# Reordered seven-product half-matrix multiplication in the FFN up-projections, with one output block summed in PSUM

A Trainium2 kernel in Tile, reviewed for correctness before it was run.

## The reference

~~~python
import jax, jax.numpy as jnp
from jax import lax
import numpy as np
D_MODEL = 1024
BATCH = 1
SEQ = 512
DEPTH = 1
CTX_LEN = 256
GRID_W = 64
N_SUB = 3
N_MOD = 3 * N_SUB
FFN_HIDDEN = 2816
GLA_HEADS = 4
GLA_DK = 128
GLA_DV = 256
GLA_KEY = GLA_HEADS * GLA_DK
GLA_VAL = GLA_HEADS * GLA_DV
GLA_RANK = 16
GLA_TAU = 16.0
GLA_CHUNK = 64
LRU_WIDTH = 1024
LRU_BLOCKS = 8
LRU_BW = LRU_WIDTH // LRU_BLOCKS
LRU_C = 8.0
CONV_K = 4
EPS = 1e-6
IN_SIZES = (GLA_KEY, GLA_KEY, GLA_VAL, GLA_VAL, GLA_RANK, GLA_RANK,
            LRU_WIDTH, LRU_WIDTH, D_MODEL, D_MODEL)
IN_WIDTH = 2 * GLA_KEY + 2 * GLA_VAL + 2 * GLA_RANK + 2 * LRU_WIDTH + 2 * D_MODEL
kernel_name = "hybrid_gla_rglru_macaron_prefix_block"
def rmsnorm(x, w):
    xf = x.astype(jnp.float32)
    y = xf * lax.rsqrt(jnp.mean(xf * xf, axis=-1, keepdims=True) + EPS)
    return (y * w.astype(jnp.float32)).astype(x.dtype)
def modulate(h, w, shift, scale):
    return rmsnorm(h, w) * (1.0 + scale) + shift
def swiglu(u, wi, wo):
    gate, up = jnp.split(u @ wi, 2, axis=-1)
    return (jax.nn.silu(gate) * up) @ wo
def ffn_half(t, m, s, nw, wi, wo):
    u = modulate(t, nw, m[3 * s], m[3 * s + 1])
    return t + 0.5 * m[3 * s + 2] * swiglu(u, wi, wo)
def flip(t):
    return jnp.flip(t, axis=1)
def dwconv_centred(t, w, b):
    L = t.shape[1]
    left = CONV_K // 2
    tp = jnp.pad(t, ((0, 0), (left, CONV_K - 1 - left), (0, 0)))
    out = b
    for j in range(CONV_K):
        out = out + tp[:, j:j + L] * w[j]
    return out
def gla_chunk(q, k, v, log_a, s0, strict):
    Bn, T, H, DK = q.shape
    DV = v.shape[-1]
    n = T // GLA_CHUNK
    q = q.reshape(Bn, n, GLA_CHUNK, H, DK)
    k = k.reshape(Bn, n, GLA_CHUNK, H, DK)
    v = v.reshape(Bn, n, GLA_CHUNK, H, DV)
    b = jnp.cumsum(log_a.reshape(Bn, n, GLA_CHUNK, H, DK), axis=2)
    b_last = b[:, :, -1:]
    q_dec = q * jnp.exp(b)
    k_inv = k * jnp.exp(-b)
    k_end = k * jnp.exp(b_last - b)
    scores = jnp.einsum('bnihd,bnjhd->bnhij', q_dec, k_inv)
    mask = jnp.tril(jnp.ones((GLA_CHUNK, GLA_CHUNK), dtype=bool), -1 if strict else 0)
    scores = jnp.where(mask, scores, 0.0)
    o_intra = jnp.einsum('bnhij,bnjhe->bnihe', scores, v)
    def step(s, inp):
        qd, ke, vv, bl = inp
        o = jnp.einsum('bihd,bhde->bihe', qd, s)
        s = s * jnp.exp(bl)[..., None] + jnp.einsum('bjhd,bjhe->bhde', ke, vv)
        return s, o
    xs = (jnp.moveaxis(q_dec, 1, 0), jnp.moveaxis(k_end, 1, 0),
          jnp.moveaxis(v, 1, 0), jnp.moveaxis(b_last[:, :, 0], 1, 0))
    s_fin, o_inter = lax.scan(step, s0, xs)
    o = o_intra + jnp.moveaxis(o_inter, 0, 1)
    return o.reshape(Bn, T, H, DV), s_fin
def rglru_scan(xc, w_r, b_r, w_i, b_i, lam, h0):
    Bn, T, W = xc.shape
    xb = xc.reshape(Bn, T, LRU_BLOCKS, LRU_BW)
    r = jax.nn.sigmoid(jnp.einsum('btnc,ncd->btnd', xb, w_r).reshape(Bn, T, W) + b_r)
    i = jax.nn.sigmoid(jnp.einsum('btnc,ncd->btnd', xb, w_i).reshape(Bn, T, W) + b_i)
    log_a = -LRU_C * r * jax.nn.softplus(-lam)
    a = jnp.exp(log_a)
    u = jnp.sqrt(-jnp.expm1(2.0 * log_a)) * (i * xc)
    def combine(e1, e2):
        a1, b1 = e1
        a2, b2 = e2
        return a1 * a2, a2 * b1 + b2
    a_cum, h_zero = lax.associative_scan(combine, (a, u), axis=1)
    h = a_cum * h0[:, None] + h_zero
    return h, h[:, -1]
def token_mixer(proj, conv_fn, init, lp, need_out):
    (fup, fb, gnorm_w, conv_w, conv_b, lru_wr, lru_br, lru_wi, lru_bi, lru_lam,
     w_out_gla, w_out_lru, w_o) = lp
    dt = proj.dtype
    split_idx = [int(s) for s in np.cumsum(IN_SIZES)[:-1]]
    q, k, v, g, fd_f, fd_b, xl, yl, ga, gb = jnp.split(proj, split_idx, axis=-1)
    Bn, T, _ = proj.shape
    f32 = jnp.float32
    def heads(t, d):
        return t.astype(f32).reshape(Bn, T, GLA_HEADS, d)
    qh = heads(q, GLA_DK) * (GLA_DK ** -0.5)
    kh = heads(k, GLA_DK)
    vh = heads(v, GLA_DV)
    la_f = heads(jax.nn.log_sigmoid(fd_f @ fup[0] + fb[0]), GLA_DK) / GLA_TAU
    la_b = heads(jax.nn.log_sigmoid(fd_b @ fup[1] + fb[1]), GLA_DK) / GLA_TAU
    s_f0, s_b0, h_f0, h_b0 = init
    o_f, s_f = gla_chunk(qh, kh, vh, la_f, s_f0, False)
    o_b, s_b = gla_chunk(flip(qh), flip(kh), flip(vh), flip(la_b), s_b0, True)
    xc = conv_fn(xl, conv_w, conv_b).astype(f32)
    hf, h_f = rglru_scan(xc, lru_wr[0], lru_br[0], lru_wi[0], lru_bi[0], lru_lam[0], h_f0)
    hb, h_b = rglru_scan(flip(xc), lru_wr[1], lru_br[1], lru_wi[1], lru_bi[1], lru_lam[1], h_b0)
    states = (s_f, s_b, h_f, h_b)
    if not need_out:
        return None, states
    o = o_f + flip(o_b)
    o = rmsnorm(o, gnorm_w) * jax.nn.silu(heads(g, GLA_DV))
    y_gla = o.reshape(Bn, T, GLA_VAL).astype(dt) @ w_out_gla
    y_lru = ((hf + flip(hb)).astype(dt) * jax.nn.gelu(yl)) @ w_out_lru
    merged = jax.nn.sigmoid(ga) * y_gla + jax.nn.sigmoid(gb) * y_lru
    return merged @ w_o, states
def setup_inputs(seed: int = 0) -> dict:
    key = jax.random.key(seed)
    ks = jax.random.split(key, 32)
    nrm = jax.random.normal
    D = D_MODEL
    p = (jax.random.uniform(ks[25], (DEPTH, 2, LRU_WIDTH), minval=0.9, maxval=0.999)) ** (1.0 / LRU_C)
    return {
        "x": nrm(ks[0], (BATCH, SEQ, D)),
        "c": nrm(ks[1], (BATCH, D)),
        "ctx": nrm(ks[2], (BATCH, CTX_LEN, D)),
        "c_ctx": nrm(ks[3], (D,)),
        "w_ada": nrm(ks[4], (DEPTH, D, N_MOD * D)) * (0.5 * D ** -0.5),
        "b_ada": nrm(ks[5], (DEPTH, N_MOD * D)) * 0.02,
        "norm_w": 1.0 + 0.05 * nrm(ks[6], (DEPTH, N_SUB, D)),
        "ffn1_wi": nrm(ks[7], (DEPTH, D, 2 * FFN_HIDDEN)) * D ** -0.5,
        "ffn1_wo": nrm(ks[8], (DEPTH, FFN_HIDDEN, D)) * FFN_HIDDEN ** -0.5,
        "ffn2_wi": nrm(ks[9], (DEPTH, D, 2 * FFN_HIDDEN)) * D ** -0.5,
        "ffn2_wo": nrm(ks[10], (DEPTH, FFN_HIDDEN, D)) * FFN_HIDDEN ** -0.5,
        "w_in": nrm(ks[11], (DEPTH, D, IN_WIDTH)) * D ** -0.5,
        "gla_fup": nrm(ks[12], (DEPTH, 2, GLA_RANK, GLA_KEY)) * GLA_RANK ** -0.5,
        "gla_fb": nrm(ks[13], (DEPTH, 2, GLA_KEY)) * 0.1,
        "gla_norm_w": 1.0 + 0.05 * nrm(ks[14], (DEPTH, GLA_DV)),
        "conv_w": nrm(ks[15], (DEPTH, CONV_K, LRU_WIDTH)) * CONV_K ** -0.5,
        "conv_b": nrm(ks[16], (DEPTH, LRU_WIDTH)) * 0.02,
        "lru_wr": nrm(ks[17], (DEPTH, 2, LRU_BLOCKS, LRU_BW, LRU_BW)) * LRU_BW ** -0.5,
        "lru_br": nrm(ks[18], (DEPTH, 2, LRU_WIDTH)) * 0.02,
        "lru_wi": nrm(ks[19], (DEPTH, 2, LRU_BLOCKS, LRU_BW, LRU_BW)) * LRU_BW ** -0.5,
        "lru_bi": nrm(ks[20], (DEPTH, 2, LRU_WIDTH)) * 0.02,
        "lru_lam": jnp.log(p) - jnp.log1p(-p),
        "w_out_gla": nrm(ks[21], (DEPTH, GLA_VAL, D)) * GLA_VAL ** -0.5,
        "w_out_lru": nrm(ks[22], (DEPTH, LRU_WIDTH, D)) * LRU_WIDTH ** -0.5,
        "w_o": nrm(ks[23], (DEPTH, D, D)) * D ** -0.5,
        "final_norm_w": 1.0 + 0.05 * nrm(ks[24], (D,)),
    }
def reference(x, c, ctx, c_ctx, w_ada, b_ada, norm_w, ffn1_wi, ffn1_wo, ffn2_wi, ffn2_wo,
              w_in, gla_fup, gla_fb, gla_norm_w, conv_w, conv_b, lru_wr, lru_br, lru_wi,
              lru_bi, lru_lam, w_out_gla, w_out_lru, w_o, final_norm_w):
    Bn, T, _ = x.shape
    rows = T // GRID_W
    def lat_conv(t, w, b):
        return dwconv_centred(t.reshape(Bn * rows, GRID_W, t.shape[-1]), w, b).reshape(Bn, T, t.shape[-1])
    f32 = jnp.float32
    zero_init = (jnp.zeros((Bn, GLA_HEADS, GLA_DK, GLA_DV), f32),
                 jnp.zeros((Bn, GLA_HEADS, GLA_DK, GLA_DV), f32),
                 jnp.zeros((Bn, LRU_WIDTH), f32),
                 jnp.zeros((Bn, LRU_WIDTH), f32))
    h, hc = x, ctx
    for l in range(DEPTH):
        last = l == DEPTH - 1
        mod = (jax.nn.silu(c) @ w_ada[l] + b_ada[l]).reshape(Bn, N_MOD, 1, D_MODEL)
        mod_c = (jax.nn.silu(c_ctx) @ w_ada[l] + b_ada[l]).reshape(N_MOD, D_MODEL)
        lat_m = [mod[:, j] for j in range(N_MOD)]
        ctx_m = [mod_c[j] for j in range(N_MOD)]
        lp = (gla_fup[l], gla_fb[l], gla_norm_w[l], conv_w[l], conv_b[l], lru_wr[l], lru_br[l],
              lru_wi[l], lru_bi[l], lru_lam[l], w_out_gla[l], w_out_lru[l], w_o[l])
        h = ffn_half(h, lat_m, 0, norm_w[l, 0], ffn1_wi[l], ffn1_wo[l])
        hc = ffn_half(hc, ctx_m, 0, norm_w[l, 0], ffn1_wi[l], ffn1_wo[l])
        uc = modulate(hc, norm_w[l, 1], ctx_m[3], ctx_m[4]) @ w_in[l]
        yc, ctx_states = token_mixer(uc, dwconv_centred, zero_init, lp, not last)
        u = modulate(h, norm_w[l, 1], lat_m[3], lat_m[4]) @ w_in[l]
        y, _ = token_mixer(u, lat_conv, ctx_states, lp, True)
        h = h + lat_m[5] * y
        h = ffn_half(h, lat_m, 2, norm_w[l, 2], ffn2_wi[l], ffn2_wo[l])
        if not last:
            hc = hc + ctx_m[5] * yc
            hc = ffn_half(hc, ctx_m, 2, norm_w[l, 2], ffn2_wi[l], ffn2_wo[l])
    return rmsnorm(h, final_norm_w)
_drawn_inputs = setup_inputs
def setup_inputs(seed=0):
    import zlib
    import numpy as np
    out = dict(_drawn_inputs(seed))
    spreads = {}
    factors = {'gla_fup': 3.137,
     'gla_fb': 8.0,
     'gla_norm_w': 8.0,
     'lru_br': 64.0,
     'lru_bi': 37.34,
     'conv_b': 3.064}
    for name, (base, spread) in spreads.items():
        noise = np.random.default_rng([zlib.crc32(name.encode()), seed]).standard_normal(out[name].shape)
        drawn = base * np.exp(spread * noise) if base else spread * noise
        out[name] = __import__('jax').numpy.asarray(drawn.astype(out[name].dtype))
    for name, factor in factors.items():
        out[name] = (out[name] * factor).astype(out[name].dtype)
    return out
~~~

## The kernel before

This version passed the check below.

Parts that the change does not touch are left out, as marked.

~~~python
from contextlib import ExitStack, contextmanager
from itertools import chain, cycle
import concourse.bass as bass
import concourse.tile as tile
from concourse import mybir
from concourse.masks import make_identity
from concourse._compat import with_exitstack
F32 = mybir.dt.float32
F32R = mybir.dt.float32r
I32 = mybir.dt.int32
AF = mybir.ActivationFunctionType
ALU = mybir.AluOpType
AX = mybir.AxisListType
PSUM = bass.MemoryType.PSUM
ORDERED = (mybir.EngineType.PE, mybir.EngineType.Activation, mybir.EngineType.DVE)
P = 128
D = 1024
KT = D // P
SEQ = 512
CTX = 256
TOK = SEQ + CTX
HID = 2816
HM = HID // P
HEADS = 4
DK = 128
DV = 256
CH = 64
TAU = 16.0
EPS = 1e-6
O_Q, O_K, O_V, O_G, O_FD, O_XL, O_YL, O_GA, O_GB = 0, 512, 1024, 2048, 3072, 3104, 4128, 5152, 6176
class Block:
    def __init__(self, ctx, tc, a):
        self.tc, self.nc, self.a = tc, tc.nc, a
        pool = lambda name, bufs=1, **k: ctx.enter_context(tc.tile_pool(name=name, bufs=bufs, **k))
        self.const = pool("const")
        self.pers = pool("pers")
        self.banks = ctx.enter_context(ExitStack())
        self.pending = []
        self.items = []
# ... lines 40 to 44 left out
    def psum(self, pairs):
        self.banks.close()
        self.pairs = pairs
        pool = lambda n: self.banks.enter_context(self.tc.tile_pool(name=self.n("ps"), bufs=n, space=PSUM, reuse_waits="tile"))
# ... lines 49 to 51 left out
    def big(self):
        return self.ps.tile([P, 1024], F32, tag="mm", name=self.n("mm"))
    def small(self):
        return self.pss.tile([P, 512], F32, tag="sm", name=self.n("sm"))
# ... lines 56 to 70 left out
    def in_order(self):
# ... lines 72 to 75 left out
        for i in traced[n:]:
            e = i.engine
            if e in ORDERED:
                if e in last:
                    self.tc.add_manual_dep(i, last[e], mybir.DependencyInfo(mybir.DependencyClass.NoSync, mybir.DependencyReason.DATA),
                                           reason="in_order")
                last[e] = i.name
    def load_raw(self, parts, kts):
        out = []
        for k in range(0, kts, 4):
            n = min(4, kts - k)
            pool, bufs = next(self.raw_pools)
            raw = pool.tile([P, 4, 256], F32, tag="raw", name=self.n("raw"), bufs=bufs)
            at = 0
            for w, r0, c0, w_cols in parts:
                src = w[r0 + k * P : r0 + (k + n) * P, c0 : c0 + w_cols].rearrange("(kt p) n -> p kt n", p=P)
                self.nc.sync.dma_start(out=raw[:, :n, at : at + w_cols], in_=src)
                at += w_cols
            out.append(raw)
        return out
    def ring(self):
        pool, bufs = next(self.piece_pools)
        t = lambda k: pool.tile([P, 512], F32R, tag="w" + k, name=self.n("w" + k), bufs=bufs)
# ... lines 99 to 121 left out
    def fetch(self, more=0):
        if self.budget is not None:
            self.budget += more
        while self.nitem < len(self.items) and self.budget != 0:
            n, make = self.items[self.nitem]
            if n == 0:
                if not self.held:
                    return
                self.held -= 1
            elif n > self.room:
                return
            self.nitem += 1
# ... lines 134 to 145 left out
    def piece_items(self, part):
        raws = {}
        w, r0, c0, w_cols = part
        def load(k):
            if k not in raws:
                pool, bufs = next(self.raw_pools)
                raws[k] = pool.tile([P, 4, 256], F32, tag="raw", name=self.n("raw"), bufs=bufs)
# ... lines 153 to 164 left out
    def kept_item(self, parts):
        def room():
            return tuple(self.kept.tile([P, 512], F32R, tag="k" + k, name=self.n("k" + k), bufs=8) for k in "hl")
# ... lines 168 to 171 left out
    def gemm(self, jobs, segs, kts=KT, order=None, shared=False):
        nc = self.nc
        for kt in order or range(kts):
            for n, (ps, w, c0, cols) in enumerate(jobs):
                for i in range(3):
                    wk = w[kt // 2][i // 2][:, kt % 2, c0 : c0 + cols]
                    for s0, width, x in segs:
                        xs = x(kt)[(0, 1, 0)[i]]
                        dst, d0 = (ps[s0 // 512], s0 % 512) if isinstance(ps, list) else (ps, s0)
                        ins = nc.tensor.matmul(
                            dst[:cols, d0 : d0 + width], wk, xs,
                            start=(kt == 0 and i == 0 and not (shared and n)), stop=(kt == kts - 1 and i == 2),
                            skip_group_check=shared,
                        )
                        if shared and kt == 0 and i == 0:
                            if n:
                                self.after(ins, first)
                            first = ins
    def half_items(self, w, r0, c0):
        nc, st = self.nc, {}
        a = lambda k, m: st["raw"][k][:, :, m * P : (m + 1) * P]
        def sub(x, y, op=ALU.subtract):
            t = self.sp.tile([P, 4, P], F32, tag="ws", name=self.n("ws"), bufs=self.sums)
            nc.gpsimd.tensor_tensor(out=t, in0=x, in1=y, op=op)
            return t
        def make(i):
            if i == 0:
                st["raw"] = self.load_raw([(w, r0, c0, 256)], KT)
                s3 = sub(a(0, 0), a(0, 1))
                s1 = sub(a(0, 1), a(1, 1), ALU.add)
                s2 = sub(s1, a(0, 0))
                st["w"] = [a(0, 0), a(1, 0), s3, sub(a(1, 0), s2), s2, a(1, 1), s1]
            src = st["w"][i]
            h, l = (t.rearrange("p (k n) -> p k n", k=4) for t in self.ring())
            self.split(h, l, src)
            return h, l
        return [(1, lambda i=i: make(i)) for i in range(7)]
    def half_operands(self, u):
        o = lambda k, t: lambda kt: u(k, t, kt)
        v = lambda j: lambda kt: self.T[j][kt]
        self.hx = [o(0, 0), o(1, 0), v(2), o(1, 1), v(1), v(3), v(0)]
    def half_sums(self, kt, x0, x1, last=None):
        nc, T = self.nc, self.T
        V = nc.vector
        def less(out, x, b, y):
            if b is None:
                V.tensor_tensor(out=out, in0=x, in1=y, op=ALU.subtract)
# ... lines 219 to 228 left out
    def half_gemm(self, N, out, fill):
        nc = self.nc
        banks = []
        t = self.tmp.tile([P, N], F32, tag="hu", name=self.n("hu"), bufs=2)
        add = lambda o, x, y: nc.vector.tensor_tensor(out=o, in0=x, in1=y, op=ALU.add)
        for i in range(7):
            h, l = self.next_w()
            ps = self.small()[:, :N]
            banks.append(ps)
            for kt in range(4):
                xh, xl = self.hx[i](kt)
                for j in range(3):
                    nc.tensor.matmul(ps, (h, h, l)[j][:, kt, :], (xh, xl, xh)[j], start=kt == 0 and j == 0, stop=kt == 3 and j == 2)
            self.done_w()
            if i == 0:
                nc.scalar.copy(t, ps)
            elif i == 1:
                c = out(0, 0)
                add(c, t, ps)
                out(0, 0, c)
            elif i == 4:
                add(t, t, ps)
                c22, c12 = out(1, 1), out(0, 1)
                add(c22, t, banks[2])
                add(c12, t, banks[3])
            elif i == 5:
                c = out(1, 0)
                add(c, c22, ps)
                out(1, 0, c)
            elif i == 6:
                add(c12, c12, ps)
                out(0, 1, c12)
                add(c22, c22, ps)
                out(1, 1, c22)
            fill(i)
    def useg(self, s, t0=0, w=None):
# ... lines 265 to 275 left out
    def columns(self, g, parts):
# ... lines 277 to 279 left out
        rows = g.tile([n, P], F32, name=f"rows_{name}")
        cols = self.const.tile([P, n], F32, name=f"cols_{name}")
        at, out = 0, {}
        for k, ap in parts:
            nc.sync.dma_start(out=rows[at : at + ap.shape[0], :], in_=ap)
            out[k] = cols[:, at : at + ap.shape[0]]
            at += ap.shape[0]
        def turn():
            ps = self.small()
            nc.tensor.transpose(ps[:, :n], rows, self.ident[:n, :n])
            nc.vector.tensor_copy(cols, ps[:, :n])
        return out, turn
    def setup(self):
        nc, a, c = self.nc, self.a, self.const
        self.ident = c.tile([P, P], F32, name="ident")
        make_identity(nc, self.ident)
        self.ones = c.tile([P, P], F32, name="ones")
# ... lines 297 to 306 left out
        self.cs = c.tile([P, KT, 2], F32, name="cs")
        self.cs4 = c.tile([P, KT, 4], F32R, name="cs4")
        for i, k in enumerate(("c", "cc")):
            ins = nc.scalar.activation(self.cs[:, :, i], v[k], AF.Silu)
            nc.vector.tensor_copy(self.cs4[:, :, 2 * i], self.cs[:, :, i])
            nc.vector.tensor_tensor(out=self.cs4[:, :, 2 * i + 1], in0=self.cs[:, :, i],
                                    in1=self.cs4[:, :, 2 * i].bitcast(F32), op=ALU.subtract)
        self.log_exp(ins)
        self.pairs4 = c.tile([4, 2], F32, name="pairs4")
        nc.vector.tensor_tensor(out=self.pairs4, in0=self.ident[:4, 0:4:2], in1=self.ident[:4, 1:4:2], op=ALU.add)
        self.ones_r = c.tile([P, 2], F32R, name="ones_r")
        nc.vector.tensor_copy(self.ones_r, self.ones[:, 0:2])
        self.mod = c.tile([P, 9, 2, KT], F32, name="mod")
        self.amul = c.tile([P, 3, 2, KT], F32, name="amul")
# ... lines 321 to 335 left out
    def masks(self):
        nc, c = self.nc, self.const
        jm = c.tile([P, P], I32, name="jm")
# ... lines 339 to 341 left out
    def lru_scales(self):
        nc, c = self.nc, self.const
        V = nc.vector
        K = 2 * KT
        y, e, m, f, g = (c.tile([P, K], F32, name=k) for k in ("sy", "se", "sm_", "sf", "sg"))
        self.s1 = c.tile([P, K], F32, name="s1")
        self.s2 = c.tile([P, K], F32, name="s2")
        self.s1n = c.tile([P, K], F32, name="s1n")
# ... lines 350 to 361 left out
        N = 9
# ... lines 363 to 375 left out
        V.scalar_tensor_tensor(out=g, in0=f, scalar=2.0, in1=g, op0=ALU.mult, op1=ALU.add)
        V.tensor_scalar(out=self.s1, in0=g, scalar1=-8.0, scalar2=None, op0=ALU.mult)
        V.tensor_scalar(out=self.s2, in0=g, scalar1=-16.0, scalar2=None, op0=ALU.mult)
        V.tensor_scalar(out=self.s1n, in0=g, scalar1=8.0, scalar2=None, op0=ALU.mult)
    def ada_parts(self, raw, k):
        t = [self.ap.tile([P, 4, 256], F32R, tag="aw" + j, name=self.n("aw" + j), bufs=3) for j in "hl"]
        self.split(*t, raw[:, 4 * k : 4 * k + 4, :])
        return t
    def ada_first(self, w):
        nc = self.nc
        whole = not isinstance(w, list)
        n = 2 if whole else 4
        ps = self.small()
        for kt in range(KT):
            if whole:
                nc.tensor.matmul(ps[:2, :256], self.cs[:, kt, :], w[:, kt, :], start=kt == 0, stop=kt == KT - 1)
            else:
                for i in range(2):
                    nc.tensor.matmul(ps[:4, :256], self.cs4[:, kt, :], w[kt // 4][i][:, kt % 4, :],
                                     start=kt == 0 and i == 0, stop=kt == KT - 1 and i == 1)
        return ps[:n, :256]
    def ada_rows(self, ps):
        n = ps.shape[0]
        rows = self.tmp.tile([4, 256], F32, tag="arow", name=self.n("arow"), bufs=2)
        self.nc.scalar.copy(rows[:n], ps)
        return rows[:n]
    def ada_turn(self, rows):
        nc = self.nc
        ps = self.small()
        for j in range(2):
            dst, r = ps[:, 2 * j : 2 * j + 2], rows[:, j * P : (j + 1) * P]
            if rows.shape[0] == 2:
                nc.tensor.transpose(dst, r, self.ident[:2, :2])
            else:
                nc.tensor.matmul(dst, r, self.pairs4, start=True, stop=True)
        return ps
    def ada_bias(self, c, t, ps):
# ... lines 413 to 417 left out
    def ada_load(self, chunk, t, k, bufs=2):
        raw = self.tmp.tile([P, 2, 256], F32, tag="apiece", name=self.n("apiece"), bufs=bufs)
# ... lines 420 to 422 left out
    def ada_mul(self, raw, acc, ns, k):
        nc = self.nc
        for kt in range(2):
            for s in range(ns):
                c = self.cs[:, 2 * k + kt, s : s + 1]
                if k == 0 and kt == 0:
                    nc.vector.tensor_scalar(out=acc[:, s, :], in0=raw[:, 0, :], scalar1=c, scalar2=None, op0=ALU.mult)
                else:
                    nc.vector.scalar_tensor_tensor(out=acc[:, s, :], in0=raw[:, kt, :], scalar=c, in1=acc[:, s, :], op0=ALU.mult, op1=ALU.add)
    def ada_split(self, w=SEQ, bufs=1):
        return [self.tmp.tile([P, w], F32R, tag="acc" + k, name=self.n("a" + k), bufs=bufs) for k in "hl"]
    def ada_raw(self, c, t):
        raw = self.ap.tile([P, KT, 256], F32, tag="araw", name=self.n("araw"), bufs=3)
# ... lines 436 to 438 left out
    def ada_gate(self):
        nc, g = self.nc, self.tmp
        raws, parts, cols = [], [], None
        for n in range(18):
            if 0 < n < 17:
                t, k = divmod(n - 1, 4)
                hi, lo = parts.pop(0)
                if k == 0:
                    ps = self.small()
                for kt in range(2):
                    for i, w in enumerate((hi, lo)):
                        nc.tensor.matmul(ps[:4, :256], self.cs4[:, 2 * k + kt, :], w[:, kt * 256 : (kt + 1) * 256],
                                         start=k == 0 and kt == 0 and i == 0, stop=k == 3 and kt == 1 and i == 1)
                if k == 0 and cols:
                    cols()
                if k == 3:
                    rows = g.tile([4, 256], F32, tag="arow", name=self.n("arow"), bufs=1)
                    nc.scalar.copy(rows, ps[:4, :256])
                    cols = lambda t=t, rows=rows: self.gate_cols(t, rows)
            if n < 16:
                while len(raws) < 2 and n + len(raws) < 16:
                    raws.append(self.ada_load(2, *divmod(n + len(raws), 4)))
                parts.append(self.ada_split())
# ... lines 462 to 465 left out
    def gate_cols(self, t, rows):
        nc = self.nc
        ps = self.small()
        for j in range(2):
            nc.tensor.matmul(ps[:, 2 * j : 2 * j + 2], rows[:, j * P : (j + 1) * P], self.pairs4, start=True, stop=True)
        k0 = 2 * t
        for s in range(2):
# ... lines 473 to 475 left out
    def ada_sum(self, acc, ns, dst, r0):
        nc, g = self.nc, self.tmp
        w = ns * 256
        hi, lo = acc
        ps = self.small()
        for s in range(ns):
            for i, x in enumerate((hi, lo)):
                nc.tensor.matmul(ps[:1, s * 256 : (s + 1) * 256], self.ones_r[:, 0:1], x[:, s * 256 : (s + 1) * 256], start=i == 0, stop=i == 1)
        row = g.tile([4, SEQ], F32, tag="ar", name=self.n("ar"), bufs=1)[:1, :w]
        nc.scalar.copy(row, ps[:1, :w])
        nc.sync.dma_start(out=dst[r0 : r0 + 2 * ns, :], in_=row.rearrange("o (r n) -> o r n", n=P))
    def ada_cols(self, jobs, ns, rows):
        nc = self.nc
        n = 2 * ns * len(jobs)
        ps = self.small()
        nc.tensor.transpose(ps[:, :n], rows, self.ident[:n, :n])
        for i, (c, t) in enumerate(jobs):
            k = c * KT + 2 * t
            for s in range(ns):
                at = 2 * ns * i + 2 * s
                nc.vector.tensor_tensor(out=self.mod[:, c, s, 2 * t : 2 * t + 2], in0=ps[:, at : at + 2],
                                        in1=self.b_ada[:, k : k + 2], op=ALU.add)
    def ada_rest(self, jobs, extra=None, bufs=2):
# ... lines 499 to 501 left out
        rows = g.tile([32, P], F32, tag="rows", name=self.n("rows"), bufs=1)[:n]
        pieces = [(c, t, k) for c, t in jobs for k in range(4)]
        raws, todo = [], []
        def piece():
            while pieces and len(raws) < bufs:
                raws.append(self.ada_load(*pieces.pop(0), bufs))
            return raws.pop(0)
        w = ns * 256
        late = 2 if bufs > 2 else 0
        for r, (c, t) in enumerate(jobs):
            acc = g.tile([P, 1 if late else 2, 256], F32, tag="acc", name=self.n("acc"), bufs=1)
            for k in range(4):
                self.ada_mul(piece(), acc, ns, k)
                if k == (3, 0, 1)[late] and len(todo) > (late > 0):
                    todo.pop(0)()
                if k < 3:
# ... lines 518 to 536 left out
        for c, t in jobs:
# ... lines 538 to 541 left out
            if c % 3 == 1:
                self.modmul(c // 3, 0, ns)
    def modmul(self, i, s0, s1, k0=0, k1=KT):
        self.nc.vector.scalar_tensor_tensor(
            out=self.amul[:, i, s0:s1, k0:k1], in0=self.mod[:, 3 * i + 1, s0:s1, k0:k1], scalar=1.0,
            in1=self.nw[:, None, i * KT + k0 : i * KT + k1].to_broadcast([P, s1 - s0, k1 - k0]), op0=ALU.add, op1=ALU.mult)
    def tt(self, shape, dt=F32):
        t = (self.tmpb or self.tmp).tile([P, self.tw], dt, tag="t", name=self.n("t"), bufs=self.tb)
# ... lines 550 to 553 left out
    def sq_acc(self, kt, s, t0=0, w=None):
        nc = self.nc
        w = (SEQ, CTX)[s] if w is None else w
        if kt == 0 and (s, t0) not in self.ssq:
            self.ssq[s, t0] = self.tmp.tile([P, w], F32, tag=f"ssq{s}_{t0}", name=self.n("ssq"), bufs=1)
# ... lines 559 to 578 left out
    def after(self, ins, first):
        self.tc.add_manual_dep(ins.ins, first.ins.name,
# ... lines 581 to 590 left out
    def modulate(self, i, s, t0=0, w=None, xs=None):
        w = (SEQ, CTX)[s] if w is None else w
        R = self.ssq[s, t0]
# ... lines 594 to 618 left out
    def begin(self, left, side, token_pool, sums_pool, sums):
        nc, a, g = self.nc, self.a, self.tmp
        V = nc.vector
        self.setup()
        xin = []
        def load(xp, t):
            xin.append(xp.tile([P, D], F32, name=f"xin{t}"))
            nc.sync.dma_start(out=xin[t], in_=a[("x", "ctx")[t // 4]][0][t % 4 * P : (t % 4 + 1) * P, :])
        raw, part, rows, cols = {}, {}, {}, {}
        ss, m, r = (g.tile([P, 8], F32, name="s" + k) for k in "smr")
        R = g.tile([P, TOK], F32, name="R0")
# ... lines 630 to 661 left out
        def factors(t0, n, pool):
# ... lines 663 to 667 left out
            for t in range(n):
                out.append(pool.tile([P, P], F32, tag="dg", name=self.n("dg"), bufs=n))
                V.tensor_scalar(out=out[t], in0=self.ident, scalar1=r[:, t0 + t : t0 + t + 1], scalar2=None, op0=ALU.mult)
            return out
        def spread(t0, dgs):
# ... lines 673 to 676 left out
            nc.scalar.copy(R[:, t0 * P : (t0 + n) * P], ps[:, : n * P])
        at = slice(0, SEQ), slice(SEQ, TOK)
        bias = lambda s, kt: self.mod[:, 0, s, kt : kt + 1]
        def normed(s, kt):
            if kt not in xs:
                xs[kt] = self.act.tile([P, TOK], F32, tag="a" + "hl"[kt // 4], name=self.n("x"), bufs=4)
            h = (self.h_l, self.h_c)[s][:, kt, :]
            V.scalar_tensor_tensor(out=xs[kt][:, at[s]], in0=h, scalar=self.amul[:, 0, s, kt : kt + 1], in1=R[:, at[s]], op0=ALU.mult, op1=ALU.mult)
        def high(s, kt):
            nc.scalar.activation(self.u_hi[:, kt, at[s]], xs[kt][:, at[s]], AF.Identity, bias=bias(s, kt))
        def low(s, kt):
            V.scalar_tensor_tensor(out=self.u_lo[:, kt, at[s]], in0=xs[kt][:, at[s]], scalar=bias(s, kt),
                                   in1=self.u_hi[:, kt, at[s]].bitcast(F32), op0=ALU.add, op1=ALU.subtract)
        def biased(s, kt):
            x = xs[kt][:, at[s]]
            nc.scalar.activation(x, x, AF.Identity, bias=bias(s, kt))
        banks, w = {}, ({}, {})
        def bank(n, s):
            if (n, s) not in banks:
                if s:
                    b = self.small()
                    banks[n, s] = [b[:, j * CTX : (j + 1) * CTX] for j in range(2)]
                else:
                    banks[n, s] = [self.small() for _ in range(2)]
            return banks[n, s]
        def products(n, s, *kts):
            for kt in kts:
# ... lines 704 to 715 left out
        sq = xp.tile([P, D], F32, name="sq")
# ... lines 717 to 724 left out
        with self.in_order():
# ... lines 726 to 782 left out
            mapped(0, 2)
            junk = self.small()
            for t in range(4, 6):
                for k in range(2):
# ... lines 787 to 933 left out
    def ffn_items(self, i, wi, wo):
        items, held = [], []
        for k0, k1 in self.parts[i]:
            for m in range(k0, k1, 2):
                cs = m * P, HID + m * P
                if m:
                    items += self.half_items(wi, 0, cs[0]) + held + self.half_items(wi, 0, cs[1])
                    held = []
                elif i == 0:
                    (g, lg), (u, lu) = (self.piece_items((wi, 0, c, 256)) for c in cs)
                    self.early = lg, lu
# ... lines 945 to 949 left out
    def ffn(self, i, first, tail, fillers, after, between, tail_pool):
        nc = self.nc
        ctx = i == 0
        W = TOK if ctx else SEQ
        N = W // 2
# ... lines 955 to 957 left out
        def silu():
            return self.tmp.tile([P, W], F32, tag="s", name=self.n("s"), bufs=2 if ctx else 3)
        def keep(s):
            acts.append([self.act.tile([P, W], F32R, tag="a" + k, name=self.n("a" + k), bufs=bufs) for k in "hl"])
            self.split(*acts[-1], s)
        def evac_gate(pg):
            s = silu()
            for k, g in zip((0, SEQ), pg):
                w = min(SEQ, W - k)
                self.last_silu = nc.scalar.activation(s[:, k : k + w], g[:, :w], AF.Silu)
            return s
        def evac_up(s, pu):
# ... lines 970 to 973 left out
            keep(s)
        def half_pair(m):
            ss = [silu(), silu()]
            at = lambda i, j: ss[i][:, j * N : (j + 1) * N]
            def gate(i, j, c=None):
                if c is not None:
                    self.last_silu = nc.scalar.activation(c, c, AF.Silu)
                return at(i, j)
            def up(i, j, c=None):
                if c is None:
                    return self.tmp.tile([P, N], F32, tag="c", name=self.n("c"), bufs=3)
                nc.vector.tensor_tensor(out=at(i, j), in0=at(i, j), in1=c, op=ALU.mult)
                if j == 1:
                    keep(ss[i])
            every = (1, 4) if m > 4 or not ctx else range(m == 2, 7)
            self.half_gemm(N, gate, lambda j: fill() if j in every and m > 2 else None)
            if held:
                held.pop()()
            self.half_gemm(N, up, lambda j: fill() if j in every else None)
        def down(acts, group, each, then=None):
# ... lines 994 to 998 left out
            for t in range(4):
                w_ = self.next_w()
                os = [self.wide(W) for _ in range(2)]
                if t == 0:
                    self.gemm([(o, w_, j * P, P) for j, o in enumerate(os)], segs, nk)
                    if ctx and then:
                        then()
                for j, o in enumerate(os):
# ... lines 1007 to 1015 left out
                self.done_w()
                if t == 0 and then and not ctx:
                    then()
        for k0, k1 in self.parts[i]:
# ... lines 1020 to 1027 left out
        for _ in fillers:
            pass
        self.log_exp(self.last_silu)
        tail_pool()
        then = None
# ... lines 1033 to 1036 left out
    def wide(self, w):
        return [self.small() for _ in range(0, w, SEQ)]
    def sums_both(self, kt, part):
        N = TOK // 2
        V, T = self.nc.vector, self.T
# ... lines 1042 to 1054 left out
    def first_latent(self, evac_gate, evac_up):
# ... lines 1056 to 1063 left out
        R = self.ssq[0, N]
# ... lines 1065 to 1070 left out
        for kt in self.paired:
            x = self.tmp.tile([P, N], F32, tag="x", name=self.n("x"), bufs=8)
# ... lines 1073 to 1082 left out
        self.T[3] = [[self.x0p.tile([P, N], F32R, tag="x0", name=self.n("T3"), bufs=KT) for _ in range(2)] for _ in range(4)]
# ... lines 1084 to 1089 left out
    def gate_weights(self, tmp, pool):
        nc = self.nc
        raw = tmp.tile([P, 2, 512], F32, tag="fur", name="fur", bufs=1)
        th = tmp.tile([96, 2, 512], F32R, tag="fut", name="fut", bufs=1)
        self.fu = pool.tile([P, 2, 512], F32R, name="fu")
# ... lines 1095 to 1112 left out
    def fd_products(self, ps, w, seg):
        _, width, x = seg
        for kt in range(KT):
            wk = w[kt // 2][:, kt % 2, :]
            for i in ((0, 1), (1, 0))[kt > 0]:
                m = (P, 96)[i]
                self.nc.tensor.matmul(ps[:m, :width], wk[:, :m], x(kt)[i], start=kt == 0 and i == 0, stop=kt == KT - 1 and i == 0)
    def log_gate(self, hd, d):
        nc, g = self.nc, self.tmp
        ps = self.big()
        for s0, w in ((0, SEQ), (SEQ, CTX)):
            nc.tensor.matmul(ps[:, s0 : s0 + w], self.fu[:, d, hd * DK : (hd + 1) * DK], self.x3[:, s0 : s0 + w], start=True, stop=True)
        fb = self.fb[:, d * HEADS + hd : d * HEADS + hd + 1]
        e = g.tile([P, TOK], F32, tag="lg_e", name=self.n("lge"), bufs=1)
        b = g.tile([P, TOK], F32, tag="lg_b", name=self.n("lgb"), bufs=2)
# ... lines 1128 to 1138 left out
    def decays(self, d, b, q, k):
        nc, g = self.nc, self.tmp
        NP = TOK // P
        mid, end = (CH - 1, P - 1) if d == 0 else (CH, 0)
        f = g.tile([P, 3, NP], F32, tag="df", name=self.n("df"), bufs=2)
# ... lines 1144 to 1146 left out
        e = g.tile([P, 3, NP], F32, tag="de", name=self.n("de"), bufs=2)
# ... lines 1148 to 1150 left out
        km = g.tile([P, TOK], F32, tag="km", name=self.n("km"), bufs=2)
        qm = self.tmpb.tile([P, SEQ], F32, tag="qm", name=self.n("qm"), bufs=2)
# ... lines 1153 to 1157 left out
    def gla_q(self, ps):
        q = self.tmp.tile([P, SEQ], F32, tag="q", name=self.n("q"), bufs=1)
        self.nc.scalar.mul(q, ps[:, :SEQ], DK ** -0.5)
        return q
    def gla_k(self, ps):
        k = self.tmp.tile([P, TOK], F32, tag="k", name=self.n("k"), bufs=1)
        at = 0
        for p, w in zip(ps, (TOK,) if len(ps) == 1 else (SEQ, CTX)):
            self.nc.scalar.copy(k[:, at : at + w], p[:, :w])
            at += w
        return k
    def gla_v(self, then):
        nc, g = self.nc, self.tmp
        w = self.next_w()
        v = self.tmpb.tile([P, 6, DV], F32, tag="v", name=self.n("v"), bufs=1)
        for t in range(6):
            ps = self.small()
            xh, xl, t0 = (self.ul_hi, self.ul_lo, t * P) if t < 4 else (self.uc_hi, self.uc_lo, (t - 4) * P)
            for kt in range(KT):
                for i in range(3):
                    nc.tensor.matmul(ps[:, :DV], (xh, xl, xh)[i][:, kt, t0 : t0 + P], w[kt // 2][i // 2][:, kt % 2, :],
                                     start=kt == 0 and i == 0, stop=kt == KT - 1 and i == 2)
            nc.scalar.copy(v[:, t, :], ps[:, :DV])
            if t == 0:
# ... lines 1182 to 1184 left out
    def gla_g(self, ps=None):
        nc, g = self.nc, self.tmp
        gs = self.tmpb.tile([P, 2, SEQ], F32, tag="gs", name=self.n("gs"), bufs=1)
        if ps is None:
            w = self.next_w()
        for e in range(2):
# ... lines 1191 to 1193 left out
            else:
                p = ps[e]
            ins = nc.scalar.activation(gs[:, e, :], p[:, :SEQ], AF.Silu)
            if ps is not None:
                self.after(ins, self.exps)
# ... lines 1199 to 1202 left out
    def gla_inner(self, dec, v):
# ... lines 1204 to 1206 left out
        for d in range(2):
            km = dec[d][1]
            kt_[d] = g.tile([P, 5, DK], F32, tag="ktok", name=self.n("ktok"), bufs=2)
            ps = self.big()
            for n, p in enumerate(order[d]):
                nc.tensor.transpose(ps[:, n * DK : (n + 1) * DK], km[:, p * P : (p + 1) * P], self.ident)
            nc.scalar.copy(kt_[d].rearrange("p a b -> p (a b)"), ps[:, : 5 * DK])
        sc = self.big()
        for d in range(2):
            qm, km, _ = dec[d]
            for p in range(4):
                t = slice(p * P, (p + 1) * P)
                nc.tensor.matmul(sc[:, d * SEQ + p * P : d * SEQ + (p + 1) * P], km[:, t], qm[:, t], start=True, stop=True)
        pm = self.tmpb.tile([P, 4, P], F32, tag="pm", name=self.n("pm"), bufs=1)
        nc.scalar.copy(pm.rearrange("p a b -> p (a b)"), sc[:, SEQ : 2 * SEQ])
# ... lines 1222 to 1224 left out
        for n in range(5):
            for d in range(2):
                p = order[d][n]
                eb, ee = (dec[d][2][:, i, p : p + 1] for i in (1, 2))
                ps = self.small()
                nc.tensor.matmul(ps[:, :DV], kt_[d][:, n, :], v[:, p, :], start=True, stop=True)
                s = g.tile([P, DV], F32, tag=f"st{d}", name=self.n("st"), bufs=2)
                if cur[d] is None:
                    nc.vector.tensor_scalar(out=s, in0=ps[:, :DV], scalar1=ee, scalar2=None, op0=ALU.mult)
                else:
                    x = g.tile([P, DV], F32, tag=f"sx{d}", name=self.n("sx"), bufs=1)
# ... lines 1236 to 1238 left out
                if n >= 1:
                    nxt = order[d][n + 1] if n < 4 else (3, 0)[d]
                    sm = self.tmpb.tile([P, DV], F32, tag=f"sm{d}", name=self.n("smid"), bufs=4)
# ... lines 1242 to 1244 left out
    def gla_outer(self, hd, dec, v, gs, pm, states, meanwhile=iter(())):
        nc = self.nc
        o = self.big()
        for p in range(4):
            t = slice(p * P, (p + 1) * P)
            for e in range(2):
                dst = o[:, e * SEQ + p * P : e * SEQ + (p + 1) * P]
                es = slice(e * P, (e + 1) * P)
                nc.tensor.matmul(dst, v[:, p, es], pm[:, p, :], start=True, stop=False)
                for d in range(2):
                    nc.tensor.matmul(dst, states[d][p][:, es], dec[d][0][:, t], start=False, stop=d == 1)
        sq, s1 = self.tt([SEQ]), self.tt([SEQ])
        nc.scalar.activation(sq, o[:, :SEQ], AF.Square)
        nc.scalar.activation(s1, o[:, SEQ : 2 * SEQ], AF.Square)
        nc.vector.tensor_tensor(out=sq, in0=sq, in1=s1, op=ALU.add)
        next(meanwhile, None)
        R = self.tt([SEQ])
# ... lines 1262 to 1267 left out
    def gla_first(self):
        w = self.next_w()
        q, k, kc, fd, fdc, *g = (self.small() for _ in range(7))
        self.gemm([(g[j], w, j * P, P) for j in range(2)], self.lat)
        self.done_w()
# ... lines 1273 to 1283 left out
    def gla(self):
        nc = self.nc
        self.cmask = self.gx.tile([P, TOK + 2], F32, name="cmask")
# ... lines 1287 to 1289 left out
        self.gnw2 = self.gx.tile([P, 2], F32, name="gnw2")
        nc.vector.tensor_scalar(out=self.gnw2, in0=self.gnw, scalar1=-0.5, scalar2=None, op0=ALU.mult)
        for hd in range(HEADS):
            if hd == 0:
                q, k, gs, fd = self.head0
                self.x3 = self.gx.tile([P, TOK], F32R, name="x3")
# ... lines 1296 to 1324 left out
    def split_tile(self, tag, src, n=KT):
        hi = self.tmp.tile([P, SEQ], F32R, tag=tag + "h", name=self.n(tag), bufs=n)
        lo = self.tmp.tile([P, SEQ], F32R, tag=tag + "l", name=self.n(tag), bufs=n)
# ... lines 1328 to 1370 left out
    def lru_gate_w(self, blk):
        nc, g = self.nc, self.tmp
        raw = g.tile([P, 4, P], F32, tag="gwr", name=self.n("gwr"), bufs=1)
        hi = g.tile([P, 4, P], F32R, tag="gwh", name=self.n("gwh"), bufs=1)
        lo = g.tile([P, 4, P], F32R, tag="gwl", name=self.n("gwl"), bufs=1)
# ... lines 1376 to 1379 left out
    def conv(self, ps, b):
        nc, g = self.nc, self.tmp
        xc = g.tile([P, TOK], F32, tag="xc", name=self.n("xc"), bufs=2)
# ... lines 1383 to 1385 left out
        for j in (0, 1, 3):
            o = j - 2
            a0, a1 = max(0, -o), max(0, o)
            for x, y in ((ps[:, :SEQ].rearrange("p (r t) -> p r t", t=CH), xc[:, :SEQ].rearrange("p (r t) -> p r t", t=CH)),
                         (ps[:, SEQ:TOK].rearrange("p (r t) -> p r t", r=1), xc[:, SEQ:TOK].rearrange("p (r t) -> p r t", r=1))):
                L = x.shape[2]
                dst = y[:, :, a0 : L - a1]
                nc.vector.scalar_tensor_tensor(out=dst, in0=x[:, :, a0 + o : L - a1 + o], scalar=w(j), in1=dst, op0=ALU.mult, op1=ALU.add)
        hi = g.tile([P, TOK], F32R, tag="xch", name=self.n("xch"), bufs=1)
        lo = g.tile([P, TOK], F32R, tag="xcl", name=self.n("xcl"), bufs=1)
        self.split(hi, lo, xc)
        return xc, hi, lo
    def lru_gates(self, b, xh, xl):
# ... lines 1399 to 1401 left out
        for d in range(2):
            pair = []
            for j, bias in ((0, self.br), (1, self.bi)):
# ... lines 1405 to 1410 left out
                t = g.tile([P, TOK], F32, tag="ri"[j] + "g", name=self.n("rg"), bufs=4)
# ... lines 1412 to 1417 left out
    def lru_decay(self, blocks):
        nc, g = self.nc, self.tmp
        st = []
        for b, xc, gates in blocks:
            for d in range(2):
                r, i = gates[d]
                c = d * KT + b
                th = g.tile([P, TOK], F32, tag="th", name=self.n("th"), bufs=4)
                e2 = g.tile([P, TOK], F32, tag="e2", name=self.n("e2"), bufs=1)
# ... lines 1427 to 1432 left out
        return st
    def lru_scan(self, b, st):
        nc = self.nc
        for r, i, th in st:
# ... lines 1437 to 1445 left out
    def gate_a(self, w, m):
# ... lines 1447 to 1449 left out
        s = self.tmp.tile([P, SEQ], F32, tag="sga", name=self.n("sga"), bufs=1)
# ... lines 1451 to 1495 left out
    def gate_b(self, whole=False):
        nc = self.nc
        w = self.next_w()
        for j in range(2):
            ps = self.big()
            self.gemm([(ps, w, j * P, P)], self.lat)
            s = self.sg.tile([P, SEQ], F32, tag="sgb", name=self.n("sgb"), bufs=6)
# ... lines 1503 to 1508 left out
    def merge(self, fillers):
# ... lines 1510 to 1514 left out
        for t in range(4):
            w = self.next_w()
            for j in range(2):
# ... lines 1518 to 1523 left out
                hi = self.zp.tile([P, SEQ], F32R, tag="z", name=f"mh{m}", bufs=KT)
                lo = self.mix.tile([P, SEQ], F32R, tag="g", name=f"ml{m}", bufs=KT)
# ... lines 1526 to 1535 left out
    def out_proj(self, mg):
# ... lines 1537 to 1540 left out
        for t0 in (0, SEQ // 2):
# ... lines 1542 to 1544 left out
            for t in range(4):
# ... lines 1546 to 1562 left out
                if t0 and t == 0:
                    self.x0 = [self.x0p.tile([P, w], F32, tag="x0", name=self.n("x0"), bufs=KT) for _ in range(KT)]
                    self.modulate(2, 0, 0, w, self.x0)
            if t0 == 0:
                self.ssq[0, w] = self.x0p.tile([P, w], F32, name="ssq_2")
# ... lines 1568 to 1578 left out
    def finish(self, s, t0, w):
# ... lines 1580 to 1594 left out
        for t in range(n):
            for k in range(2):
                o = self.tmp.tile([P, 512], F32, tag=("oo", "s")[k], name=self.n("oo"), bufs=2 + k)
# ... lines 1598 to 1602 left out
    def rstd_cols(self, ps, nt, mean, pool):
        nc = self.nc
        m, r, t = (pool.tile([P, 8], F32, tag=f"rs{k}", name=self.n("rs"), bufs=2)[:, :nt] for k in range(3))
# ... lines 1606 to 1643 left out
    def run(self, ctx, dump=None):
        nc, tc = self.nc, self.tc
        dump = dump or (lambda *k: None)
        pool = lambda name: tc.tile_pool(name=name, bufs=1, reuse_waits="tile")
        right = ctx.enter_context(ExitStack())
        rpool = lambda name: right.enter_context(tc.tile_pool(name=name, bufs=1, reuse_waits="tile", side="right"))
        side = lambda name: tc.tile_pool(name=name, bufs=1, reuse_waits="tile", side="right")
# ... lines 1651 to 1653 left out
        self.h_l = self.pers.tile([P, KT, SEQ], F32, name="h_l")
        self.hg = self.const.tile([P, 2, KT], F32, name="hg")
# ... lines 1656 to 1659 left out
        with pool("ctxp") as cp, pool("act1") as self.act:
            self.h_c = cp.tile([P, KT, CTX], F32, name="h_c")
            N = TOK // 2
            self.sums = 4
            def token_pool():
                up = rpool("u1")
                self.u_hi, self.u_lo = (up.tile([P, KT, TOK], F32R, name="u_" + k) for k in ("hi", "lo"))
                self.ul_hi, self.ul_lo, self.uc_hi, self.uc_lo = (
                    u[:, :, c] for c in (slice(0, SEQ), slice(SEQ, TOK)) for u in (self.u_hi, self.u_lo))
            with pool("load") as self.tmp:
                self.T = [[None] * 4 for _ in range(4)]
                def sums_pool(i, araw):
# ... lines 1672 to 1674 left out
                    for kt in (2 * i, 2 * i + 1):
                        self.T[0][kt] = [u[:, kt, N:] for u in (self.u_hi, self.u_lo)]
                        for k in range(1, 4):
                            self.T[k][kt] = [tp.tile([P, N], F32R, name=f"T{k}{kt}{j}") for j in "hl"]
# ... lines 1679 to 1681 left out
            with ExitStack() as st:
                self.tmp = st.enter_context(pool("ffn1"))
                def tail_pool():
# ... lines 1685 to 1688 left out
                    cp = self.ucp.enter_context(tc.tile_pool(name="uc", bufs=1, reuse_waits="tile", side="right"))
                    self.ul_hi, self.ul_lo = (up.tile([P, KT, SEQ], F32R, name="ul_" + k) for k in ("hi", "lo"))
                    self.uc_hi, self.uc_lo = (cp.tile([P, KT, CTX], F32R, name="uc_" + k) for k in ("hi", "lo"))
# ... lines 1692 to 1701 left out
        with pool("mix") as self.mix:
            self.zg = [self.mix.tile([P, SEQ], F32, tag="g", name=f"zg{k}", bufs=KT) for k in range(KT)]
# ... lines 1704 to 1715 left out
            with pool("zlp") as zp:
                self.zl = [zp.tile([P, SEQ], F32, tag="z", name=f"zl{k}", bufs=KT) for k in range(KT)]
# ... lines 1718 to 1733 left out
        with pool("act2") as self.act, pool("ffn2") as self.tmp:
            N = SEQ // 2
            self.T = [[[self.tmp.tile([P, N], F32R, name=f"T{k}{kt}{j}") for j in "hl"] for kt in range(4)] for k in range(3)] + [None]
# ... lines 1737 to 1739 left out
_NAMES = ["x", "c", "ctx", "c_ctx", "w_ada", "b_ada", "norm_w", "ffn1_wi", "ffn1_wo", "ffn2_wi", "ffn2_wo",
# ... lines 1741 to 1745 left out
_INS = _NAMES
_OUTS = [((1, 512, 1024), "float32")]
def kernel(**inputs):
# ... lines 1749 to 1755 left out
    for name in _INS:
        a = _np.ascontiguousarray(inputs[name])
        arrays[f"in_{name}_dram"] = a
        args.append(nc.dram_tensor(f"in_{name}_dram", a.shape, _mybir.dt.from_np(a.dtype), kind="ExternalInput").ap())
    for i, (shape, dtype) in enumerate(_OUTS):
        dt = _mybir.dt.from_np(_np.dtype(dtype))
        args.append(nc.dram_tensor(f"out_{i}_dram", shape, dt, kind="ExternalOutput").ap())
# ... lines 1763 to 1768 left out
~~~

## The change

The FFN input projections use a seven-product Strassen–Winograd scheme over 2×2 blocks. This version moves the `s3` product ahead of the second plain product, so that the product of `a(1, 0)` and `u(1, 0)` can accumulate directly onto the first product's PSUM bank. The upper left output block is then finished by TensorE and goes straight to its consumer, Silu for the gate or a multiply for the up half. That removes one VectorE add and one temporary per half multiplication.

~~~diff
--- before.py
+++ after.py
@@ -199,18 +199,18 @@
                 st["raw"] = self.load_raw([(w, r0, c0, 256)], KT)
                 s3 = sub(a(0, 0), a(0, 1))
                 s1 = sub(a(0, 1), a(1, 1), ALU.add)
                 s2 = sub(s1, a(0, 0))
-                st["w"] = [a(0, 0), a(1, 0), s3, sub(a(1, 0), s2), s2, a(1, 1), s1]
+                st["w"] = [a(0, 0), s3, a(1, 0), sub(a(1, 0), s2), s2, a(1, 1), s1]
             src = st["w"][i]
             h, l = (t.rearrange("p (k n) -> p k n", k=4) for t in self.ring())
             self.split(h, l, src)
             return h, l
         return [(1, lambda i=i: make(i)) for i in range(7)]
     def half_operands(self, u):
         o = lambda k, t: lambda kt: u(k, t, kt)
         v = lambda j: lambda kt: self.T[j][kt]
-        self.hx = [o(0, 0), o(1, 0), v(2), o(1, 1), v(1), v(3), v(0)]
+        self.hx = [o(0, 0), v(2), o(1, 0), o(1, 1), v(1), v(3), v(0)]
     def half_sums(self, kt, x0, x1, last=None):
         nc, T = self.nc, self.T
         V = nc.vector
         def less(out, x, b, y):
@@ -232,25 +232,24 @@
         t = self.tmp.tile([P, N], F32, tag="hu", name=self.n("hu"), bufs=2)
         add = lambda o, x, y: nc.vector.tensor_tensor(out=o, in0=x, in1=y, op=ALU.add)
         for i in range(7):
             h, l = self.next_w()
-            ps = self.small()[:, :N]
+            ps = banks[0] if i == 2 else self.small()[:, :N]
             banks.append(ps)
             for kt in range(4):
                 xh, xl = self.hx[i](kt)
                 for j in range(3):
-                    nc.tensor.matmul(ps, (h, h, l)[j][:, kt, :], (xh, xl, xh)[j], start=kt == 0 and j == 0, stop=kt == 3 and j == 2)
+                    nc.tensor.matmul(ps, (h, h, l)[j][:, kt, :], (xh, xl, xh)[j], start=kt == 0 and j == 0 and i != 2,
+                                     stop=kt == 3 and j == 2, skip_group_check=i == 2)
             self.done_w()
             if i == 0:
                 nc.scalar.copy(t, ps)
-            elif i == 1:
-                c = out(0, 0)
-                add(c, t, ps)
-                out(0, 0, c)
+            elif i == 2:
+                out(0, 0, ps)
             elif i == 4:
                 add(t, t, ps)
                 c22, c12 = out(1, 1), out(0, 1)
-                add(c22, t, banks[2])
+                add(c22, t, banks[1])
                 add(c12, t, banks[3])
             elif i == 5:
                 c = out(1, 0)
                 add(c, c22, ps)
@@ -976,9 +975,9 @@
             ss = [silu(), silu()]
             at = lambda i, j: ss[i][:, j * N : (j + 1) * N]
             def gate(i, j, c=None):
                 if c is not None:
-                    self.last_silu = nc.scalar.activation(c, c, AF.Silu)
+                    self.last_silu = nc.scalar.activation(at(i, j), c, AF.Silu)
                 return at(i, j)
             def up(i, j, c=None):
                 if c is None:
                     return self.tmp.tile([P, N], F32, tag="c", name=self.n("c"), bufs=3)
~~~

## The check

The check is the build for the chip, then a run in the instruction-level simulator with its race detector on. The run must end, and the outputs must be finite and agree with the reference within bounds. The ways it can end:

A. it passes
B. a data race: two accesses to the same memory (SBUF, PSUM or DRAM) that nothing orders, a PSUM bank conflict among them
C. a semaphore race: a wait that different increments can meet, or an increment or clear that is not ordered with a wait and can change what the wait sees
D. deadlock or hang: instructions wait on each other for ever, whether the build finds the cycle, the simulator stops, or the run times out
E. NaN or inf turns up in an output or on the way
F. wrong values: finite, but they differ from the reference by more than the check allows
G. a read of memory that was never written or still holds another tile's data, or an access out of bounds
H. the build refuses the kernel: no space, an operand or instruction that the hardware rules do not allow, or a check of the builder such as low-precision accumulation
I. the chip stops the program with an error

## The review, before the run

**Pairing of operands.** The weight list becomes `a(0,0), s3, a(1,0), a(1,0)-s2, s2, a(1,1), s1`. The moving list becomes `o(0,0), v(2), o(1,0), o(1,1), v(1), v(3), v(0)`. Both swap positions 1 and 2 and nothing else, so every product keeps its partner.

`banks` still gets one entry per trip: b0, b1, b0 again, b3. The `s3` product is therefore `banks[1]`, which the new add names, and `banks[3]` is unchanged.

**The reused bank (least trusted place).** Trip 0 writes b0 with `start` on its first matmul. ScalarE reads it with `nc.scalar.copy(t, ps)`, and trip 2 writes it again.
- `t` must hold the first product alone, because trip 4 uses it. The copy is traced before the trip 2 matmuls and overlaps their bytes, so Tile makes the write wait for the read. The same ordering prevents a bank collision between ScalarE and TensorE.
- In trip 2 the flag is `start=kt == 0 and j == 0 and i != 2`, always false. The Trainium skill's PSUM page says that a matmul without the first flag adds where the written bit is set. Trip 0 set the bits of columns 0..N-1 on all quadrants.
- `small()` is `[P, 512]` F32, one whole 2 KiB bank. The `start` of trip 1, or of a filler's tile, falls in another bank and cannot clear these bits.
- `stop` on trip 0 does not clear bits, by the same page. The `shared` path of `gemm` also leans on this: job 0's stop precedes later jobs' last additions to the same bank.
- Trip 2 adds to a closed group, and `skip_group_check=i == 2` covers that.
- The result is read after trip 2's last matmul, a tracked dependency on b0.

**PSUM slots.** A half multiplication now takes six tiles instead of seven. b0 lives through trip 2, b1 from trip 1 through trip 4, and b3 through trip 4. With b4, at most three of these are needed together.

Fillers can run after trips 1 to 3 while b1 is held. The `ada_rest` pieces shown take a bank only now and then and use it at once. `wide` needs four singles for a pair of TOK-wide outputs, so this phase should have up to eight. No cycle appears.

**SBUF slots.** Tag `c` has three buffers. The up half used four such tiles and now uses three: c22, c12, c10. For tag `s`, `ss[0]` is first written at trip 2 and `ss[1]` at trip 4, still in allocation order. `ws` tiles are created in the same order, and `s3` is now freed earlier. Ring pieces and `next_w`/`done_w` counts are unchanged.

**Consumers.**
- `gate(0, 0, ps)` runs `activation(at(i, j), c, AF.Silu)` from PSUM into its SBUF slice, both N wide. For the other blocks `c` is `at(i, j)` itself, so they remain in place as before.
- `up(0, 0, ps)` multiplies an SBUF tile by one PSUM tile, so VectorE has only one PSUM input.
- `keep(ss[0])` runs at `j == 1`, after block (0,0) was written at trip 2.
- `last_silu` still ends on block (1,1) at trip 6.

**Uninitialised reads.** `v(2)` is now read one trip earlier. In the first paired gate (m = 2) no fill runs, since it requires `m > 2`. All T tiles must therefore already be traced before that multiplication begins.

**Numerics.** One fp32 add moves from VectorE into PSUM accumulation, with no change of dtype or magnitude. N is 384 or 256, within a bank.

What remains is a builder or simulator objection to reopening a closed group, and pool details in the parts left out.

A 0.92, B 0.01, C 0.01, D 0.02, E 0.005, F 0.02, G 0.005, H 0.01, I 0.00

Forecast: A

## The result

The version passed the check. It also gave the right result on a Trainium2 chip.

## Which parts matter

Each of these was run through the same check:

- the change without its part at lines 203 to 203 (from `st["w"] = [a(0, 0), a(1, 0), s3, sub(a(1, 0), s2), s2, a(1, 1), s1]`) of the kernel before: gave wrong values ("output 0 (1, 512, 1024): relative error 4.774e-01 (under 2e-2 is asked for); farthest at (0, 289, 225): -2.5182645320892334 for 2.910653591156006")
- the change without its part at lines 212 to 212 (from `self.hx = [o(0, 0), o(1, 0), v(2), o(1, 1), v(1), v(3), v(0)]`) of the kernel before: gave wrong values ("output 0 (1, 512, 1024): relative error 4.667e-01 (under 2e-2 is asked for); farthest at (0, 287, 691): 0.15762245655059814 for -4.293125629425049")
- the change without its part at lines 241 to 241 (from `nc.tensor.matmul(ps, (h, h, l)[j][:, kt, :], (xh, xl, xh)[j], start=kt`) of the kernel before: gave wrong values ("output 0 (1, 512, 1024): relative error 9.019e-02 (under 2e-2 is asked for); farthest at (0, 83, 499): -1.2894482612609863 for -2.3759193420410156")

## Why

The change reorders two of seven products and lets TensorE do one addition. Four places carry the risk.

**Pairing.** Trip `i` multiplies the weight `st["w"][i]` by the moving operand `self.hx[i]`. Both lists swap positions 1 and 2, so `s3` still meets `v(2)` and `a(1, 0)` still meets `o(1, 0)`. The two lists stand in different functions, and nothing in the builder ties them together. With either list left in the old order the kernel still ran to the end. The relative error was then 4.774e-01 (old weights) or 4.667e-01 (old operands), where under 2e-2 is asked for.

**Accumulation across groups.** Block (0,0) is `a(0, 0)` times `u(0, 0)` plus `a(1, 0)` times `u(1, 0)`. Trip 0 starts b0 and sets its written bits. Trip 2 takes `banks[0]` again with `start=kt == 0 and j == 0 and i != 2`, which is never true there, so its matmuls add.

Nothing in between clears those bits, because `small()` gives each tile a whole bank and the `start` of trip 1, or of a filler, therefore acts on another one. With the old matmul line, trip 2 starts a fresh group and overwrites the first product. That run gave 9.019e-02, which fits the loss of one of two terms in one of four blocks.

**The saved first product.** Trip 4 needs the first product alone, and it comes from `nc.scalar.copy(t, ps)` at trip 0. The copy is traced before the trip 2 matmuls, on the same bytes, so Tile makes TensorE wait for ScalarE. That wait keeps `t` correct and keeps the two engines off one bank. Moving the copy behind trip 2 would put the sum of two products into `t` (not run).

**Names that follow the order.** The `s3` product now sits in `banks[1]`, as the trip 4 line says. With `banks[2]` kept, c22 would have taken b0, which by then holds the finished (0,0) block (not run).

The gate consumer now writes `activation(at(i, j), c, AF.Silu)`. With `c` as destination, Silu would have gone back into PSUM and left the (0,0) slice of `ss[0]` unwritten before `up` reads it (not run). The `up` consumer needs no edit, because its multiply has one SBUF and one PSUM input.

Tile counts fall, though b0 is now held through trip 2 and the `s3` bank from one trip earlier. A half multiplication takes six PSUM tiles instead of seven, and the up half takes three `c` tiles from three buffers instead of four.

**What stays open.** The run with the old matmul line dropped `skip_group_check` together with the new `start`. It therefore does not show whether a reopened group would be refused without that flag. No run shows whether the kernel became faster.

## On a chip

The Trainium skill's page on PSUM says that the chip raises no error when accumulation bits are wrong, and that ScalarE and TensorE on one bank and quadrant at once can corrupt data; a simulator pass leaves both open to its model of PSUM. This version also gave the right result on a Trainium2 chip, which supports the reopened group on silicon. No timing is shown.

## The review in hindsight

The forecast of A was right. The deciding step was the one on the reused bank: `start` is always false in trip 2, the bits set in trip 0 survive because every `small()` tile is a whole bank, and the copy into `t` comes first. The run with the old matmul line confirms that this flag carries the sum.

The check that "Both swap positions 1 and 2 and nothing else" was the other load-bearing step. The two runs with one list left in the old order confirm it. The remaining doubts, a builder or simulator objection to reopening a closed group and the pool details in the parts left out, were answered by the pass, though the need for `skip_group_check=i == 2` remains untested.

## What to carry to other kernels

When products in a scheme are reordered, check every list and every index that counts by position: weights, moving operands and saved results. One list left behind still ran here and gave finite wrong values. When a later matmul group is to add onto an earlier one in the same PSUM bank, check that none of its matmuls has a start flag, that no other start falls in that bank and quadrant in between, and, in Tile, that any copy of the earlier partial sum is traced before the addition.
